# A change to a kernel

A Trainium2 kernel in Tile. Each change is traced through the code before it is run; then its result is given, and at the end why.

## The inputs

From the reference program:

~~~python
D_MODEL = 1024
BATCH = 1
SEQ = 1024
DEPTH = 2
DEC_BATCH = 8
DEC_SEQ = 1
PAST_LEN = 1024
PAGE_SIZE = 128
N_A_LAYERS = DEPTH // 2
N_B_LAYERS = DEPTH - N_A_LAYERS
CONV_WIDTH = 3
HEAD_DIM = 64
N_HEADS = D_MODEL // HEAD_DIM
N_KV_HEADS = N_HEADS // 4
GROUP = N_HEADS // N_KV_HEADS
WINDOW = 128
D_FF = -(-8 * D_MODEL // (3 * 256)) * 256
ROPE_THETA = 10000.0
EPS = 1e-6
kernel_name = "yoco_shortconv_swa_sink_decoder_step"
_drawn_inputs = setup_inputs
def setup_inputs(seed: int = 0) -> dict:
    key = jax.random.key(seed)
    ks = jax.random.split(key, 24)
    f32 = jnp.float32
    D = D_MODEL
    def nrm(k, shape, scale):
        return jax.random.normal(k, shape, f32) * scale
    def gain(k, shape):
        return 1.0 + 0.05 * jax.random.normal(k, shape, f32)
    return {
        "x_prompt": nrm(ks[0], (BATCH, SEQ, D), 1.0),
        "x_sample": nrm(ks[1], (DEC_BATCH, DEC_SEQ, D), 1.0),
        "cache_conv": nrm(ks[2], (N_A_LAYERS, DEC_BATCH, CONV_WIDTH - 1, D), 1.0),
        "cache_k": nrm(ks[3], (DEC_BATCH, WINDOW, N_KV_HEADS, HEAD_DIM), 1.0),
        "cache_v": nrm(ks[4], (DEC_BATCH, WINDOW, N_KV_HEADS, HEAD_DIM), 1.0),
        "norm_a": gain(ks[5], (N_A_LAYERS, D)),
        "w_in_a": nrm(ks[6], (N_A_LAYERS, D, 3 * D), D ** -0.5),
        "conv_w": nrm(ks[7], (N_A_LAYERS, CONV_WIDTH, D), CONV_WIDTH ** -0.5),
        "w_out_a": nrm(ks[8], (N_A_LAYERS, D, D), D ** -0.5),
        "norm_kv": gain(ks[9], (D,)),
        "w_kv": nrm(ks[10], (D, 2 * N_KV_HEADS * HEAD_DIM), D ** -0.5),
        "norm_b": gain(ks[11], (N_B_LAYERS, D)),
        "w_q": nrm(ks[12], (N_B_LAYERS, D, N_HEADS * HEAD_DIM), D ** -0.5),
        "w_o": nrm(ks[13], (N_B_LAYERS, N_HEADS * HEAD_DIM, D), (N_HEADS * HEAD_DIM) ** -0.5),
        "sinks": nrm(ks[14], (N_B_LAYERS, N_HEADS), 0.5),
        "norm_ffn": gain(ks[15], (DEPTH, D)),
        "w_gu": nrm(ks[16], (DEPTH, D, 2 * D_FF), D ** -0.5),
        "w_down": nrm(ks[17], (DEPTH, D_FF, D), D_FF ** -0.5),
        "norm_final": gain(ks[18], (D,)),
    }
def setup_inputs(seed=0):
    import zlib
    import numpy as np
    out = dict(_drawn_inputs(seed))
    spreads = {}
    factors = {'norm_b': 8.0, 'sinks': 30.143}
    for name, (base, spread) in spreads.items():
        noise = np.random.default_rng([zlib.crc32(name.encode()), seed]).standard_normal(out[name].shape)
        drawn = base * np.exp(spread * noise) if base else spread * noise
        out[name] = __import__('jax').numpy.asarray(drawn.astype(out[name].dtype))
    for name, factor in factors.items():
        out[name] = (out[name] * factor).astype(out[name].dtype)
    return out
~~~

## The kernel

This version passes the check below. Parts that the changes do not touch are left out, as marked.

~~~python
from contextlib import ExitStack
from functools import partial
import numpy as np
import concourse.bass as bass
import concourse.tile as tile
from concourse import mybir
from concourse._compat import with_exitstack
F32 = mybir.dt.float32
F32R = mybir.dt.float32r
I32 = mybir.dt.int32
AF = mybir.ActivationFunctionType
ALU = mybir.AluOpType
AX = mybir.AxisListType
P = 128
D = 1024
NC = D // P
SEQ = 1024
NS = 8
T = SEQ + NS
DFF = 2816
NJ = DFF // P
W = 128
NKV = 4
HD = 64
EPS = 1e-6
MAGIC = 1597463007.0
NEG = -3.0e38
TT = [(0, 384), (384, 768), (768, T)]
CONV_ROUNDS = [(0, 4), (4, 8)]
FFN_ROUNDS = [(0, 5), (5, 10), (10, 15), (15, 18), (18, 22)]
S_GAIN = 0
S_CONVW = 48
S_SINK = 72
S_SROW = 88
S_NEG = 89
S_N = 90
C_ID, C_ONE, C_MU, C_MC, C_MP = range(5)
@with_exitstack
def trunk_kernel(ctx, tc, A):
    nc = tc.nc
    V, S, G, PE, Q = nc.vector, nc.scalar, nc.gpsimd, nc.tensor, nc.sync
    const = ctx.enter_context(tc.tile_pool(name="const", bufs=1))
    nt = ctx.enter_context(tc.tile_pool(name="nt", bufs=2))
    wp = ctx.enter_context(tc.tile_pool(name="wp", bufs=3))
    dr = ctx.enter_context(tc.tile_pool(name="dr", bufs=1, space=bass.MemoryType.DRAM))
    x = const.tile([P, NC, T], F32, name="x")
    Hh = const.tile([P, NC, T], F32R, name="Hh")
    Hl = const.tile([P, NC, T], F32R, name="Hl")
    cst = const.tile([P, 5, P], F32, name="cst")
    sm = const.tile([P, S_N], F32, name="sm")
    inv = const.tile([P, T], F32, name="inv")
    inv_tok = const.tile([P, len(TT), 4], F32, name="inv_tok")
# ... lines 53 to 55 left out
    def bc(ap, n):
        return ap[:, None, :].broadcast_to([P, n, P])
    def gain(i, k):
        return sm[:, S_GAIN + i * NC + k : S_GAIN + i * NC + k + 1]
    def fetch(src, n):
        raw = wp.tile([P, 1024], F32, name="wraw", bufs=3)
        Q.dma_start(raw[:, :n], src)
        return raw
    def load_w(src, n, lo=V, rows=None, raw=None, parts=1):
        raw = fetch(src, n) if raw is None else raw
        wh = wp.tile([P, 1024], F32R, name="wh", bufs=4)
        wl = wp.tile([P, 1024], F32R, name="wl", bufs=4)
        if rows is not None:
            gi, k0, nk = rows
            g = sm[:, S_GAIN + gi * NC + k0 : S_GAIN + gi * NC + k0 + nk]
            r3 = raw[:, :n].rearrange("p (k c) -> p k c", k=nk)
            G.tensor_tensor(
                r3, r3, g[:, :, None].broadcast_to([P, nk, n // nk]), op=ALU.mult
            )
        for i in range(parts):
            c = slice(i * n // parts, (i + 1) * n // parts)
            S.activation(wh[:, c], raw[:, c], AF.Copy)
            lo.tensor_tensor(wl[:, c], raw[:, c], wh[:, c].bitcast(F32), op=ALU.subtract)
        return wh, wl
    pools = []
    def mm_tile():
        return pools[-1].tile([P, 512], F32, name="mm")
    pending = []
    def later(groups, fn):
        if groups:
            pending.append([groups, fn])
        else:
            fn()
    def tick():
        for p in pending:
            p[0] -= 1
        while pending and pending[0][0] <= 0:
            pending.pop(0)[1]()
    def mm3(out, wh, wl, col0, xs, part=None):
        n = len(xs)
        for i in range(n) if part is None else part:
            xh, xl = xs[i]
            c = slice(col0 + i * P, col0 + (i + 1) * P)
            PE.matmul(out, wh[:, c], xh, start=i == 0, stop=False)
            PE.matmul(out, wh[:, c], xl, start=False, stop=False)
            PE.matmul(out, wl[:, c], xh, start=False, stop=i == n - 1)
        if i == n - 1:
            tick()
    def h_chunks(a, b):
        return [(Hh[:, k, a:b], Hl[:, k, a:b]) for k in range(NC)]
    def split(hi, lo, src, eng=V):
        S.activation(hi, src, AF.Copy)
        eng.tensor_tensor(lo, src, hi.bitcast(F32), op=ALU.subtract)
    def new_acc():
        return nt.tile([P, 384], F32, name="acc")
    def sq_acc(acc, k, a, b, eng=None):
        w = b - a
        xc = x[:, k, a:b]
        sq = acc if k == 0 else nt.tile([P, 384], F32, name="sq")
        if eng is None:
            S.activation(sq[:, :w], xc, AF.Square)
        else:
            eng.tensor_tensor(sq[:, :w], xc, xc, op=ALU.mult)
        if k:
            G.tensor_tensor(acc[:, :w], acc[:, :w], sq[:, :w], op=ALU.add)
    def token_blocks(ti):
        w = TT[ti][1] - TT[ti][0]
        nb = w // P
        at = [(t * P, t * P, P) for t in range(nb)]
        if w % P:
            at.append((w - P, nb * P, w % P))
        return at
    def rms_tokens(acc, ti):
        at = token_blocks(ti)
        n = len(at)
        ps = mm_tile()
        for t, (o, _, _) in enumerate(at):
            PE.matmul(ps[:, t : t + 1], acc[:, o : o + P], ones[:, 0:1], start=True, stop=True)
        st = nt.tile([P, 2, 4], F32, name="nst", bufs=1)
        v, z = st[:, 0, :n], st[:, 1, :n]
        y = inv_tok[:, ti, :n]
        V.tensor_scalar(v, ps[:, :n], 1.0 / D, EPS, op0=ALU.mult, op1=ALU.add)
        V.tensor_scalar(
            y.bitcast(I32), v.bitcast(I32), -0.5, MAGIC, op0=ALU.mult, op1=ALU.add
        )
        for _ in range(3):
            V.tensor_tensor(z, y, y, op=ALU.mult)
            V.scalar_tensor_tensor(z, z, -0.5, v, op0=ALU.mult, op1=ALU.mult)
            V.scalar_tensor_tensor(y, z, 1.5, y, op0=ALU.add, op1=ALU.mult)
        dg = nt.tile([P, 384], F32, name="dg", bufs=1)
        for t, (_, c, m) in enumerate(at):
            V.tensor_scalar(
                dg[:, c : c + m], ident[:, P - m :], y[:, t : t + 1], None, op0=ALU.mult
            )
        return dg
    def spread(dg, ti):
        w = TT[ti][1] - TT[ti][0]
        ib = mm_tile()
        PE.matmul(ib[:, :w], ones, dg[:, :w], start=True, stop=True)
        return ib[:, :w]
    def stats(acc, ti, first, second, then=None):
        a, b = TT[ti]
        def one():
            dg = rms_tokens(acc, ti)
            def two():
                S.activation(inv[:, a:b], spread(dg, ti), AF.Copy)
                if then is not None:
                    then()
            later(second - first, two)
        later(first, one)
    def prep(k, a, b, gi):
        hi, lo, xc = Hh[:, k, a:b], Hl[:, k, a:b], x[:, k, a:b]
        if gi is None:
            split(hi, lo, xc)
        else:
            S.activation(hi, xc, AF.Copy, scale=gain(gi, k))
            V.scalar_tensor_tensor(
                lo, xc, gain(gi, k), hi.bitcast(F32), op0=ALU.mult, op1=ALU.subtract
            )
    def x_add(ps, m, a, b):
        V.tensor_tensor(x[:, m, a:b], ps, x[:, m, a:b], op=ALU.add)
    def down_round(hid, w_dram, nk, gi=None, after_tile=None):
        per = 8 // nk
        n = per * nk * P
        def unit(u):
            k = min(per, NC - u * per) * nk * P
            return load_w(w_dram[:, u * n : u * n + k], k)
        def part(w, m, a, b):
            ps = mm_tile()
            mm3(
                ps[:, : b - a], *w, (m % per) * nk * P,
                [(h[:, a:b], l[:, a:b]) for h, l in hid],
            )
            x_add(ps[:, : b - a], m, a, b)
        if after_tile is None:
            for m in range(NC):
                if m % per == 0:
                    w = unit(m // per)
                for a, b in TT:
                    part(w, m, a, b)
            return
        units = [unit(u) for u in range(-(-NC // per))]
        for ti, (a, b) in enumerate(TT):
            acc = new_acc()
            for m in range(NC):
                part(units[m // per], m, a, b)
                sq_acc(acc, m, a, b)
                if gi != "final":
                    prep(m, a, b, gi)
            after_tile(acc, ti)
    def conv_mixer():
        with tc.tile_pool(name="cv", bufs=2) as cv:
            us = cv.tile([P, NC, NS], F32, name="us", bufs=1)
            upre = cv.tile([P, 2, NS], F32, name="upre", bufs=1)
            ulast = cv.tile([P, NC, 2], F32, name="ulast", bufs=1)
            inv2 = cv.tile([P, T], F32, name="inv2", bufs=1)
            raw0 = start()
            cw = lambda i, j: sm[:, S_CONVW + i * 3 + j : S_CONVW + i * 3 + j + 1]
            cc = cv.tile([P, NC, 2, NS], F32, name="cin", bufs=1)
            Q.dma_start(cc, A["cconv"])
            def gate(cv, i, ti, pcxb, ub, hh, hl):
# ... lines 217 to 223 left out
                c = cv.tile([P, 384], F32, name="cc")
                V.tensor_tensor(c[:, :w], pc[:, :w], inv2[:, a:b], op=ALU.mult)
                V.tensor_tensor(ub[:, 2 + a : 2 + pb], px[:, :pw], c[:, :pw], op=ALU.mult)
                y = cv.tile([P, 384], F32, name="cy")
# ... lines 228 to 251 left out
            for i in range(NC):
# ... lines 253 to 259 left out
                ub = cv.tile([P, 2 + SEQ], F32, name="ub")
                G.memset(ub[:, 0:2], 0.0)
                hh = cv.tile([P, T], F32R, name="chh", bufs=4)
                hl = cv.tile([P, T], F32R, name="chl", bufs=4)
                for ti, (a, b) in enumerate(TT):
# ... lines 265 to 279 left out
                    else:
                        ev()
                hid.append((hh, hl))
                r0, r1 = CONV_ROUNDS[rnd]
                if i == r1 - 1:
                    after = None
                    if i == NC - 1:
                        after = lambda acc, ti: stats(acc, ti, 2, 4 if ti == 2 else 8)
                    down_round(hid, A[f"w_out{rnd}"], r1 - r0, 1, after)
                    hid = []
                    rnd += 1
            Q.dma_start(A["o_cp"], ulast)
            Q.dma_start(A["o_cs"], us)
    def ffn(layer, gi, after):
        with tc.tile_pool(name=f"ff{layer}", bufs=2) as ff:
            hid = []
            rnd = 0
            wg = A[f"w_gu{layer}"]
            for j in range(NJ):
                ug = load_w(wg[:, (2 * j) * 1024 : (2 * j + 1) * 1024], 1024)
                uu = load_w(wg[:, (2 * j + 1) * 1024 : (2 * j + 2) * 1024], 1024)
                hh = ff.tile([P, T], F32R, name="fhh", bufs=5)
                hl = ff.tile([P, T], F32R, name="fhl", bufs=5)
                for a, b in TT:
                    w = b - a
                    xs = h_chunks(a, b)
                    pg = mm_tile()
                    mm3(pg[:, :w], *ug, 0, xs)
                    sg = ff.tile([P, 384], F32, name="sg")
                    V.tensor_tensor(sg[:, :w], pg[:, :w], inv[:, a:b], op=ALU.mult)
                    S.activation(sg[:, :w], sg[:, :w], AF.Silu)
                    pu = mm_tile()
                    mm3(pu[:, :w], *uu, 0, xs)
                    h = ff.tile([P, 384], F32, name="fh")
                    V.tensor_tensor(h[:, :w], pu[:, :w], sg[:, :w], op=ALU.mult)
                    V.tensor_tensor(h[:, :w], h[:, :w], inv[:, a:b], op=ALU.mult)
                    split(hh[:, a:b], hl[:, a:b], h[:, :w])
                hid.append((hh, hl))
                r0, r1 = FFN_ROUNDS[rnd]
                if j == r1 - 1:
                    last = rnd == len(FFN_ROUNDS) - 1
                    down_round(
                        hid, A[f"w_down{layer}_{rnd}"], r1 - r0, gi,
                        after if last else None,
                    )
                    hid = []
                    rnd += 1
    def attention():
        qd = dr.tile([NKV, 2, 2, 32, 4, T], F32, name="qd")
        kd = dr.tile([2, 2, 32, NKV, T], F32, name="kd")
        with tc.tile_pool(name="at", bufs=1) as at:
            k2 = at.tile([P, NKV, SEQ], F32R, name="k2")
            with tc.tile_pool(name="ro", bufs=1) as ro:
                rotary_projections(ro, qd, kd, k2)
            first_psum.close()
            vt = {}
            with (
                tc.tile_pool(name="psa", bufs=3, space=bass.MemoryType.PSUM) as psp,
                tc.tile_pool(name="psb", bufs=1, space=bass.MemoryType.PSUM) as ps2,
                tc.tile_pool(name="bl", bufs=1) as bl,
            ):
                pools.append(psp)
                attend(ps2, at, bl, qd, kd, k2, vt)
    def rotary_projections(ro, qd, kd, k2):
        rope = ro.tile([P, 2, T], F32, name="rope")
        Q.dma_start(rope, A["rope"])
        def rope_pair(wa, wb, a, b, q_scale, first=False):
# ... lines 347 to 352 left out
            m = [ro.tile([P, 384], F32, name=f"rm{i}")[:, :w] for i in range(4)]
# ... lines 354 to 363 left out
            st = ro.tile([P, 4, 384], F32R, name="stg", bufs=2)[:, :, :w]
# ... lines 365 to 406 left out
    def attend(ps2, at, bl, qd, kd, k2, vt):
# ... lines 408 to 411 left out
        def value_rows(name, c0):
            ps = mm_tile()
            for k in range(NC):
                wh, wl = wv[k // 4]
                c = slice((k % 4) * 256, (k % 4 + 1) * 256)
                hh, hl = Hh[:, k, c0 : c0 + P], Hl[:, k, c0 : c0 + P]
                PE.matmul(ps[:, :256], hh, wh[:, c], start=k == 0, stop=False)
                PE.matmul(ps[:, :256], hl, wh[:, c], start=False, stop=False)
                PE.matmul(ps[:, :256], hh, wl[:, c], start=False, stop=k == NC - 1)
            vt[name] = at.tile([P, 256], F32, name=f"vt{name}")
            tok = inv_tok[:, 2, 2:3] if name == "s" else inv_tok[:, name // 3, name % 3 : name % 3 + 1]
            S.activation(vt[name], ps[:, :256], AF.Copy, scale=tok)
            if name == 7:
                Q.dma_start(A["o_vp"], vt[7])
            if name == "s":
                Q.dma_start(A["o_vn"], vt["s"][P - NS : P])
        def softmax_rows(comb, n):
            st = bl.tile([P, 3, 4], F32, name="st", bufs=3)
# ... lines 430 to 442 left out
        def new_comb():
            return bl.tile([P, 4, W + 1], F32, name="comb", bufs=3)
        class Block:
            def __init__(self, g, i):
                self.g, self.i = g, i
            def load(self):
                self.q = []
                t0 = self.i * W
                for hl in range(2):
                    t = bl.tile([P, 4, W], F32R, name=f"q{hl}", bufs=3)
                    for dup in range(2):
                        Q.dma_start(
                            t[64 * dup : 64 * dup + 64].bitcast(F32),
                            qd[self.g, hl, :, :, :, t0 : t0 + W].rearrange(
                                "ab d h t -> (ab d) h t"
                            ),
                        )
                    self.q.append(t)
            def scores(self):
                g, i = self.g, self.i
                sc = ps2.tile([P, 4, 256], F32, name="sc")
# ... lines 464 to 484 left out
            def turn(self):
                pt = ps2.tile([P, 4, W], F32, name="pt")
                for s in range(4):
                    PE.transpose(pt[:, s, :], self.comb[:, s, 0:W], ident)
                pc = bl.tile([P, 4, W], F32, name="pc", bufs=2)
                V.tensor_tensor(pc, pt, bc(cst[:, C_MC, :], 4), op=ALU.mult)
                self.pv = [(vt[self.i], pc)]
                if self.i:
                    pu = bl.tile([P, 4, W], F32, name="pu", bufs=2)
                    V.tensor_tensor(pu, pt, bc(cst[:, C_MP, :], 4), op=ALU.mult)
                    self.pv.append((vt[self.i - 1], pu))
            def values(self):
                g, t0 = self.g, self.i * W
                po = ps2.tile([P, 4, W], F32, name="po", bufs=2)
# ... lines 499 to 506 left out
        class Samples:
            def load(self):
                q0 = bl.tile([P, 2, 2, 8, NS], F32, name="qs")
                kn = bl.tile([P, 2, 2, NS], F32, name="kn")
                G.memset(q0, 0.0)
                for hl in range(2):
                    for g in range(NKV):
                        r = slice(64 * (g % 2), 64 * (g % 2) + 64)
                        Q.dma_start(
                            q0[r, hl, g // 2, 4 * (g % 2) : 4 * (g % 2) + 4, :],
                            qd[g, hl, :, :, :, SEQ:T].rearrange("ab d h t -> (ab d) h t"),
                        )
                    for par in range(2):
                        Q.dma_start(
                            kn[64 * par : 64 * par + 64, hl],
                            kd[hl, :, :, par::2, SEQ:T].rearrange("ab d g t -> (ab d) g t"),
                        )
                G.tensor_tensor(q0[:, 0], q0[:, 0], q0[:, 1], op=ALU.add)
                G.tensor_tensor(kn[:, 0], kn[:, 0], kn[:, 1], op=ALU.add)
                self.q = q0
                self.kc = []
                for h in range(2):
                    t = wp.tile([P, 4, 2, W], F32, name="wraw", bufs=3)
                    Q.dma_start(t, A["kcT"][:, 4 * h : 4 * h + 4])
                    G.tensor_copy(
                        t[:, :, :, W - 1],
                        kn[:, 0, :, 4 * h : 4 * h + 4].rearrange("p g n -> p n g"),
                    )
                    self.kc.append(t)
            def scores(self):
# ... lines 537 to 544 left out
                ss = nt.tile([P, P], F32, name="sq")
                S.activation(ss, sT[:, :P], AF.Copy)
                sc = ps2.tile([P, 4, 256], F32, name="sc")
# ... lines 548 to 552 left out
            def turn(self):
                pt = ps2.tile([P, 4, W], F32, name="pt")
                PE.transpose(pt[:, 0, :], self.comb[:, 0, 0:W], ident)
                self.pT = nt.tile([P, P], F32, name="sq")
                S.activation(self.pT, pt[:, 0, :], AF.Copy)
                self.vc = []
                for h in range(2):
                    t = wp.tile([P, 4, 256], F32, name="wraw", bufs=3)
# ... lines 561 to 565 left out
            def values(self):
                po = ps2.tile([P, 4, W], F32, name="po", bufs=2).rearrange("p a b -> p (a b)")
# ... lines 568 to 575 left out
                for g in range(NKV):
                    pr, par = g // 2, g % 2
                    r = slice(64 * par, 64 * par + 64)
                    split(
                        Hh[r, 4 * pr : 4 * pr + 4, SEQ:T], Hl[r, 4 * pr : 4 * pr + 4, SEQ:T],
                        po[r, pr, 4 * par : 4 * par + 4, :],
                    )
        def out_projection(ti):
            a, b = TT[ti]
            w = b - a
            acc = new_acc()
            xs = h_chunks(a, b)
            for m in range(NC):
                u = load_w(A["w_o"][:, m * 1024 : (m + 1) * 1024], 1024, lo=G)
                ps = mm_tile()
                for part in (range(0, 4), range(4, 8)):
                    mm3(ps[:, :w], *u, 0, xs, part)
                    yield
                x_add(ps[:, :w], m, a, b)
                sq_acc(acc, m, a, b)
            for m in range(NC):
                prep(m, a, b, 4)
            stats(acc, ti, 2, 4)
        def value_steps():
            for i in list(range(8)) + ["s"]:
                value_rows(i, T - W if i == "s" else i * W)
                yield
        fill = value_steps()
        left = 9
        def fill_in(n):
            nonlocal left
            for _ in range(n):
                next(fill, None)
                left -= 1
        work = []
        ends = []
        for a, b in TT:
            blocks = [Block(g, i) for i in range(a // W, min(b, SEQ) // W) for g in range(NKV)]
            if b == T:
                blocks.insert(2, Samples())
            work += blocks
            ends.append(len(work))
        for wk in work[:3]:
            wk.load()
        fill_in(3)
        work[0].scores()
# ... lines 622 to 624 left out
        ti = 0
        for i in range(len(work) + 1):
# ... lines 627 to 635 left out
            if i == ends[ti]:
                for _ in fill:
                    pass
                fill = out_projection(ti)
                left = 16
                ti += 1
        for _ in fill:
            pass
    def start():
        a, b = TT[0]
        warm = nt.tile([P, 2, 4], F32, name="nst", bufs=1)
        G.memset(warm, 0.0)
        S.activation(warm, warm, AF.Square)
        Q.dma_start(sm, A["small"])
        raw = [wp.tile([P, 1024], F32, name="wraw", bufs=3) for _ in range(3)]
        for k in range(NC):
            Q.dma_start(x[:, k, a:b], A["xT"][:, k, a:b])
            if k in (0, 2):
                c = slice(256 * k, 256 * k + 512)
                Q.dma_start(raw[0][:, c], A["w_in"][:, c])
            if k == 5:
                Q.dma_start(raw[1], A["w_in"][:, 1024:2048])
        Q.dma_start(raw[2], A["w_in"][:, 2048:3072])
        Q.dma_start(cst, A["cst"])
        for a, b in TT[1:]:
            Q.dma_start(x[:, :, a:b], A["xT"][:, :, a:b])
        return raw
    first_psum = ExitStack()
    pools.append(
        first_psum.enter_context(
            tc.tile_pool(name="ps1", bufs=8, space=bass.MemoryType.PSUM)
        )
    )
    conv_mixer()
    ffn(0, None, lambda acc, ti: stats(acc, ti, 2, 4 if ti == 2 else 8))
    attention()
    with tc.tile_pool(name="ps3", bufs=8, space=bass.MemoryType.PSUM) as psp:
        pools.append(psp)
        def final(acc, ti):
            a, b = TT[ti]
            last = b == T
            def one():
                dg = rms_tokens(acc, ti)
                if last:
                    while pending:
                        pending.pop(0)[1]()
                later(0 if last else 2 + ti, partial(two, dg))
            def two(dg):
                iv = spread(dg, ti)
                S.activation(inv[:, a:b], iv, AF.Copy)
                for n in range(4):
                    later(0 if last else n + ti, partial(scale, iv, 2 * n))
            def scale(iv, k0):
                for k in (k0, k0 + 1):
                    y = x[:, k, a:b]
                    if k in ((1, 4, 7), (), (4, 5))[ti]:
                        G.tensor_tensor(y, y, inv[:, a:b], op=ALU.mult)
                        S.activation(y, y, AF.Copy, scale=gain(5, k))
                    else:
                        V.scalar_tensor_tensor(
                            y, y, gain(5, k), iv, op0=ALU.mult, op1=ALU.mult
                        )
                Q.dma_start(A["o_y"][:, k0 : k0 + 2, a:b], x[:, k0 : k0 + 2, a:b])
            later(0 if last else 2, one)
        ffn(1, "final", final)
        Q.dma_start(A["o_ks"], A["cache_k"])
        Q.dma_start(A["o_vs"], A["cache_v"])
        Q.dma_start(A["o_c0"], A["cache_c"])
def _units(w, cols, nk, k0=0):
    return [
        w[(k0 + k) * P : (k0 + k + 1) * P, c] for c in cols for k in range(nk)
    ]
def _pack(parts):
    return np.ascontiguousarray(np.concatenate(parts, axis=1))
def _chunk_cols(m):
    return slice(m * P, (m + 1) * P)
def _prepare(i):
# ... lines 713 to 727 left out
    small.append(np.tile(sk, NS).reshape(P, 1))
# ... lines 729 to 748 left out
    chunks = [_chunk_cols(m) for m in range(NC)]
    for r, (r0, r1) in enumerate(CONV_ROUNDS):
        a[f"w_out{r}"] = _pack(_units(f["w_out_a"][0], chunks, r1 - r0, r0))
    for l in range(2):
        a[f"w_gu{l}"] = _pack(
            _units(
                f["w_gu"][l],
                [_chunk_cols(s * NJ + jj) for jj in range(NJ) for s in range(2)],
                NC,
            )
        )
        for r, (r0, r1) in enumerate(FFN_ROUNDS):
            a[f"w_down{l}_{r}"] = _pack(_units(f["w_down"][l], chunks, r1 - r0, r0))
    wk, wv = f["w_kv"][:, : NKV * HD], f["w_kv"][:, NKV * HD :]
    kcols = np.arange(NKV * HD).reshape(NKV, 2, 32).transpose(1, 2, 0).reshape(2, P)
    a["w_k"] = _pack(_units(wk, list(kcols), NC))
    a["w_v"] = _pack(_units(wv, [slice(0, 256)], NC))
    qc = np.arange(D).reshape(NKV, 4, 2, 32).transpose(0, 2, 3, 1)
# ... lines 767 to 783 left out
_OUTS = {
# ... lines 785 to 795 left out
def kernel(**inputs):
# ... lines 797 to 800 left out
    A = {
        n: nc.dram_tensor(n, v.shape, mybir.dt.from_np(v.dtype), kind="ExternalInput").ap()
        for n, v in arrays.items()
    }
    for n, s in _OUTS.items():
        A[n] = nc.dram_tensor(n, s, F32, kind="ExternalOutput").ap()
# ... lines 807 to 813 left out
    def heads(t):
        n = t.shape[-1]
        return np.asarray(t).reshape(32, NKV, 2, n).transpose(3, 1, 2, 0).reshape(n, NKV, HD)
# ... lines 817 to 827 left out
~~~

## The check

Each version is built for the chip and then run in the instruction-level simulator with its race detector on. The run must end, and the outputs must be finite and agree with the reference within bounds. A version can fail by a data race, a semaphore race, a deadlock, NaN or inf, wrong values, a read of memory that it has not written, or a refusal by the build. The simulator fills memory that was never written with NaN and refuses most reads of bytes that still belong to an earlier tile. Tile gives a tile its slot at its first write; tiles of one tag take their slots in the order in which the code first writes them, while other ready work may be reordered; a deadlock over slots is found when the kernel is built.

## Change 1, to the kernel above

~~~diff
--- before.py
+++ after.py
@@ -26,8 +26,13 @@
 MAGIC = 1597463007.0
 NEG = -3.0e38
 TT = [(0, 384), (384, 768), (768, T)]
+TH = T // 2
+TS = TH // 2
+FT = [(i * TS, (i + 1) * TS) for i in range(4)]
+NP = NJ // 2
 CONV_ROUNDS = [(0, 4), (4, 8)]
-FFN_ROUNDS = [(0, 5), (5, 10), (10, 15), (15, 18), (18, 22)]
+HID = [c for m in range(NP) for c in (m, m + NP)]
+FFN_ROUNDS = [(0, 4), (4, 8), (8, 12), (12, 16), (16, 18), (18, 22)]
 S_GAIN = 0
 S_CONVW = 48
 S_SINK = 72
@@ -43,6 +48,8 @@
     nt = ctx.enter_context(tc.tile_pool(name="nt", bufs=2))
     wp = ctx.enter_context(tc.tile_pool(name="wp", bufs=3))
     dr = ctx.enter_context(tc.tile_pool(name="dr", bufs=1, space=bass.MemoryType.DRAM))
+    xd = dr.tile([P, NC, T], F32, name="xd")
+    hd = dr.tile([NJ, P, 2, T], F32, name="hd")
     x = const.tile([P, NC, T], F32, name="x")
     Hh = const.tile([P, NC, T], F32R, name="Hh")
     Hl = const.tile([P, NC, T], F32R, name="Hl")
@@ -79,7 +86,10 @@
         return wh, wl
     pools = []
     def mm_tile():
-        return pools[-1].tile([P, 512], F32, name="mm")
+        pool, pairs = pools[-1]
+        if pairs:
+            return pool.tile([P, 2, 512], F32, name="mm2")[:, 0]
+        return pool.tile([P, 512], F32, name="mm")
     pending = []
     def later(groups, fn):
         if groups:
@@ -118,22 +128,21 @@
             eng.tensor_tensor(sq[:, :w], xc, xc, op=ALU.mult)
         if k:
             G.tensor_tensor(acc[:, :w], acc[:, :w], sq[:, :w], op=ALU.add)
-    def token_blocks(ti):
-        w = TT[ti][1] - TT[ti][0]
+    def token_blocks(w):
         nb = w // P
         at = [(t * P, t * P, P) for t in range(nb)]
         if w % P:
             at.append((w - P, nb * P, w % P))
         return at
-    def rms_tokens(acc, ti):
-        at = token_blocks(ti)
+    def rms_tokens(acc, w, y):
+        at = token_blocks(w)
         n = len(at)
         ps = mm_tile()
         for t, (o, _, _) in enumerate(at):
             PE.matmul(ps[:, t : t + 1], acc[:, o : o + P], ones[:, 0:1], start=True, stop=True)
-        st = nt.tile([P, 2, 4], F32, name="nst", bufs=1)
+        st = nt.tile([P, 3, 4], F32, name="nst", bufs=1)
         v, z = st[:, 0, :n], st[:, 1, :n]
-        y = inv_tok[:, ti, :n]
+        y = st[:, 2, :n] if y is None else y[:, :n]
         V.tensor_scalar(v, ps[:, :n], 1.0 / D, EPS, op0=ALU.mult, op1=ALU.add)
         V.tensor_scalar(
             y.bitcast(I32), v.bitcast(I32), -0.5, MAGIC, op0=ALU.mult, op1=ALU.add
@@ -148,17 +157,16 @@
                 dg[:, c : c + m], ident[:, P - m :], y[:, t : t + 1], None, op0=ALU.mult
             )
         return dg
-    def spread(dg, ti):
-        w = TT[ti][1] - TT[ti][0]
+    def spread(dg, w):
         ib = mm_tile()
         PE.matmul(ib[:, :w], ones, dg[:, :w], start=True, stop=True)
         return ib[:, :w]
     def stats(acc, ti, first, second, then=None):
         a, b = TT[ti]
         def one():
-            dg = rms_tokens(acc, ti)
+            dg = rms_tokens(acc, b - a, inv_tok[:, ti])
             def two():
-                S.activation(inv[:, a:b], spread(dg, ti), AF.Copy)
+                S.activation(inv[:, a:b], spread(dg, b - a), AF.Copy)
                 if then is not None:
                     then()
             later(second - first, two)
@@ -174,7 +182,48 @@
             )
     def x_add(ps, m, a, b):
         V.tensor_tensor(x[:, m, a:b], ps, x[:, m, a:b], op=ALU.add)
-    def down_round(hid, w_dram, nk, gi=None, after_tile=None):
+    k0, k1 = slice(0, 4), slice(4, 8)
+    extra = {}
+    owed = []
+    def extra_splits(s):
+        a0, b0 = FT[s]
+        a1, b1 = FT[2 + s]
+        for e, src in enumerate((x[:, k1, a1:b1], x[:, k0, a1:b1], x[:, k1, a0:b0])):
+            split(extra["h"][:, e, :, a0:b0], extra["l"][:, e, :, a0:b0], src)
+    def ffn_operands(ti):
+        s = ti % 2
+        a0, b0 = FT[s]
+        a1, b1 = FT[2 + s]
+        if ti < 2:
+            for k in (k0, k1):
+                split(Hh[:, k, a0:b0], Hl[:, k, a0:b0], x[:, k, a0:b0])
+            return
+        b11, b12, b21, b22 = (x[:, k, c] for k in (k0, k1) for c in (slice(a0, b0), slice(a1, b1)))
+        split(Hh[:, k1, a1:b1], Hl[:, k1, a1:b1], b22)
+        V.tensor_tensor(b11, b12, b11, op=ALU.subtract)
+        split(Hh[:, k0, a1:b1], Hl[:, k0, a1:b1], b11)
+        G.tensor_tensor(b12, b22, b12, op=ALU.subtract)
+        V.tensor_tensor(b22, b22, b11, op=ALU.subtract)
+        G.tensor_tensor(b21, b21, b22, op=ALU.subtract)
+        if extra:
+            extra_splits(s)
+        else:
+            owed.append(s)
+    def ffn_tile(acc, ti, gi, first, second):
+        a, b = FT[ti]
+        Q.dma_start(xd[:, :, a:b], x[:, :, a:b])
+        def one():
+            dg = rms_tokens(acc, b - a, None)
+            def two():
+                iv = spread(dg, b - a)
+                for k in range(NC):
+                    V.scalar_tensor_tensor(
+                        x[:, k, a:b], x[:, k, a:b], gain(gi, k), iv, op0=ALU.mult, op1=ALU.mult
+                    )
+                ffn_operands(ti)
+            later(second - first, two)
+        later(first, one)
+    def down_round(hid, w_dram, nk, gi=None, after_tile=None, tiles=TT):
         per = 8 // nk
         n = per * nk * P
         def unit(u):
@@ -195,12 +244,13 @@
                     part(w, m, a, b)
             return
         units = [unit(u) for u in range(-(-NC // per))]
-        for ti, (a, b) in enumerate(TT):
+        for ti in (0, 2, 1, 3) if tiles is FT else range(len(tiles)):
+            a, b = tiles[ti]
             acc = new_acc()
             for m in range(NC):
                 part(units[m // per], m, a, b)
                 sq_acc(acc, m, a, b)
-                if gi != "final":
+                if gi not in ("ffn", "final"):
                     prep(m, a, b, gi)
             after_tile(acc, ti)
     def conv_mixer():
@@ -282,64 +332,239 @@
                 hid.append((hh, hl))
                 r0, r1 = CONV_ROUNDS[rnd]
                 if i == r1 - 1:
-                    after = None
+                    after, tiles = None, TT
                     if i == NC - 1:
-                        after = lambda acc, ti: stats(acc, ti, 2, 4 if ti == 2 else 8)
-                    down_round(hid, A[f"w_out{rnd}"], r1 - r0, 1, after)
+                        tiles = FT
+                        after = lambda acc, ti: ffn_tile(acc, ti, 1, 2, 5)
+                    down_round(hid, A[f"w_out{rnd}"], r1 - r0, "ffn", after, tiles)
                     hid = []
                     rnd += 1
             Q.dma_start(A["o_cp"], ulast)
             Q.dma_start(A["o_cs"], us)
-    def ffn(layer, gi, after):
-        with tc.tile_pool(name=f"ff{layer}", bufs=2) as ff:
-            hid = []
-            rnd = 0
-            wg = A[f"w_gu{layer}"]
-            for j in range(NJ):
-                ug = load_w(wg[:, (2 * j) * 1024 : (2 * j + 1) * 1024], 1024)
-                uu = load_w(wg[:, (2 * j + 1) * 1024 : (2 * j + 2) * 1024], 1024)
-                hh = ff.tile([P, T], F32R, name="fhh", bufs=5)
-                hl = ff.tile([P, T], F32R, name="fhl", bufs=5)
-                for a, b in TT:
-                    w = b - a
-                    xs = h_chunks(a, b)
-                    pg = mm_tile()
-                    mm3(pg[:, :w], *ug, 0, xs)
-                    sg = ff.tile([P, 384], F32, name="sg")
-                    V.tensor_tensor(sg[:, :w], pg[:, :w], inv[:, a:b], op=ALU.mult)
-                    S.activation(sg[:, :w], sg[:, :w], AF.Silu)
-                    pu = mm_tile()
-                    mm3(pu[:, :w], *uu, 0, xs)
-                    h = ff.tile([P, 384], F32, name="fh")
-                    V.tensor_tensor(h[:, :w], pu[:, :w], sg[:, :w], op=ALU.mult)
-                    V.tensor_tensor(h[:, :w], h[:, :w], inv[:, a:b], op=ALU.mult)
-                    split(hh[:, a:b], hl[:, a:b], h[:, :w])
-                hid.append((hh, hl))
-                r0, r1 = FFN_ROUNDS[rnd]
-                if j == r1 - 1:
-                    last = rnd == len(FFN_ROUNDS) - 1
-                    down_round(
-                        hid, A[f"w_down{layer}_{rnd}"], r1 - r0, gi,
-                        after if last else None,
-                    )
-                    hid = []
-                    rnd += 1
-    def attention():
+    def pair_units(w_dram, own):
+        def load(n):
+            w = w_dram[:, n * 2048 : (n + 1) * 2048]
+            r1, r2 = fetch(w[:, 0:1024], 1024), fetch(w[:, 1024:2048], 1024)
+            if own(n) is None:
+                r3 = wp.tile([P, 1024], F32, name="wraw", bufs=3)
+                s1, s4 = r3[:, 0:512], r3[:, 512:1024]
+            else:
+                s1, s4 = own(n)
+            a11, a21 = r1[:, 0:512], r1[:, 512:1024]
+            a12, a22 = r2[:, 0:512], r2[:, 512:1024]
+            tiles = []
+            out = []
+            def parts(src):
+                if len(out) % 2 == 0:
+                    tiles.append(
+                        (
+                            wp.tile([P, 1024], F32R, name="wh", bufs=4),
+                            wp.tile([P, 1024], F32R, name="wl", bufs=4),
+                        )
+                    )
+                c = slice(512 * (len(out) % 2), 512 * (len(out) % 2) + 512)
+                wh, wl = tiles[-1][0][:, c], tiles[-1][1][:, c]
+                split(wh, wl, src)
+                out.append((wh, wl))
+            G.tensor_tensor(s1, a21, a22, op=ALU.add)
+            parts(a11)
+            G.tensor_tensor(a21, a11, a21, op=ALU.subtract)
+            parts(s1)
+            G.tensor_tensor(a11, s1, a11, op=ALU.subtract)
+            parts(a11)
+            G.tensor_tensor(s4, a12, a11, op=ALU.subtract)
+            parts(s4)
+            parts(a21)
+            parts(a12)
+            parts(a22)
+            return dict(zip((1, 5, 6, 3, 7, 2, 4), out))
+        return load
+    def gate_up(layer, ff):
+        def tmp(i):
+            return x[:, i // 2, (i % 2) * TH : (i % 2 + 1) * TH].rearrange(
+                "p (s c) -> p s c", s=2
+            )
+        def col(t, i):
+            return t[:, i * TH : (i + 1) * TH].rearrange("p (s c) -> p s c", s=2)
+        p1, p5 = col(inv, 0), col(inv, 1)
+        us = ff.tile([P, 2 * TH], F32, name="u23", bufs=1)
+        u2, u3 = col(us, 0), col(us, 1)
+        sg = {q: tmp(8 + i) for i, q in enumerate((11, 12, 21, 22))}
+        hi = {q: tmp(2 * i) for i, q in enumerate((11, 12, 21, 22))}
+        hv = {q: tmp(2 * i + 1) for i, q in enumerate((11, 12, 21, 22))}
+        def own(n):
+            if n < 2:
+                return None
+            k = 6 + n % 2
+            return x[:, k, 0:512], x[:, k, TH : TH + 512]
+        load = pair_units(A[f"w_gu{layer}"], own)
+        eh, el = extra["h"], extra["l"]
+        def operand(p, k, s):
+            c0, c1 = slice(*FT[s]), slice(*FT[2 + s])
+            if p in (1, 2, 3, 5):
+                k += 4 * (p in (2, 3))
+                c = c0 if p in (1, 2) else c1
+                return Hh[:, k, c], Hl[:, k, c]
+            e = (6, 7, 4).index(p)
+            return eh[:, e, k, c0], el[:, e, k, c0]
+        def group(ps, w, p, s, first):
+            wh, wl = w[p]
+            for k in range(4):
+                xh, xl = operand(p, k, s)
+                c = slice(k * P, (k + 1) * P)
+                for i, (lhs, rhs) in enumerate(((wh, xh), (wh, xl), (wl, xh))):
+                    PE.matmul(
+                        ps[:, s, :TS], lhs[:, c], rhs, start=first and k == 0 and i == 0,
+                        stop=k == 3 and i == 2, skip_group_check=not first,
+                    )
+            tick()
+        def finish(m, q, s):
+            S.activation(hi[q][:, s].bitcast(F32R), hv[q][:, s], AF.Copy)
+            V.tensor_tensor(
+                hv[q][:, s].bitcast(F32R), hv[q][:, s], hi[q][:, s], op=ALU.subtract
+            )
+            if s.stop == 2:
+                k = (11, 12, 21, 22).index(q)
+                c = slice(TH * (q % 2 == 0), TH * (q % 2 == 0) + TH)
+                Q.dma_start(
+                    hd[2 * m + (q > 20), :, :, c],
+                    x[:, k, :].rearrange("p (h c) -> p h c", h=2),
+                )
+        def gate_step(p, banks, s, m):
+            X, Y, Z = (b[:, s, :TS] for b in banks)
+            if p == 1:
+                S.activation(p1[:, s], X, AF.Copy)
+            elif p == 5:
+                S.activation(p5[:, s], Y, AF.Copy)
+            elif p == 6:
+                S.activation(u2[:, s], X, AF.Copy)
+            elif p == 3:
+                V.tensor_tensor(sg[12][:, s], Y, u2[:, s], op=ALU.add)
+                S.activation(sg[12][:, s], sg[12][:, s], AF.Silu)
+            elif p == 7:
+                S.activation(u3[:, s], X, AF.Copy)
+                G.tensor_tensor(sg[22][:, s], u3[:, s], p5[:, s], op=ALU.add)
+                S.activation(sg[22][:, s], sg[22][:, s], AF.Silu)
+            elif p == 2:
+                V.tensor_tensor(sg[11][:, s], Z, p1[:, s], op=ALU.add)
+                S.activation(sg[11][:, s], sg[11][:, s], AF.Silu)
+            else:
+                S.activation(sg[21][:, s], X, AF.Silu)
+        def up_step(p, banks, s, m):
+            X, Y, Z = (b[:, s, :TS] for b in banks)
+            if p == 1:
+                S.activation(p1[:, s], X, AF.Copy)
+            elif p == 5:
+                S.activation(p5[:, s], Y, AF.Copy)
+            elif p == 6:
+                S.activation(u2[:, s], X, AF.Copy)
+            elif p == 3:
+                V.tensor_tensor(hv[12][:, s], Y, u2[:, s], op=ALU.add)
+                V.tensor_tensor(hv[12][:, s], hv[12][:, s], sg[12][:, s], op=ALU.mult)
+                finish(m, 12, s)
+            elif p == 7:
+                S.activation(u3[:, s], X, AF.Copy)
+                G.tensor_tensor(hv[22][:, s], u3[:, s], p5[:, s], op=ALU.add)
+                G.tensor_tensor(hv[22][:, s], hv[22][:, s], sg[22][:, s], op=ALU.mult)
+                finish(m, 22, s)
+            elif p == 2:
+                V.tensor_tensor(hv[11][:, s], Z, p1[:, s], op=ALU.add)
+                V.tensor_tensor(hv[11][:, s], hv[11][:, s], sg[11][:, s], op=ALU.mult)
+                finish(m, 11, s)
+            else:
+                V.tensor_tensor(hv[21][:, s], X, sg[21][:, s], op=ALU.mult)
+                finish(m, 21, s)
+        bank = {1: 0, 6: 0, 7: 0, 4: 0, 5: 1, 3: 1, 2: 2}
+        for n in range(2 * NP):
+            m, step = n // 2, up_step if n % 2 else gate_step
+            w = load(n)
+            banks = [pools[-1][0].tile([P, 2, 512], F32, name="mm2") for _ in range(3)]
+            for subs in ((0,), (1,)) if n == 0 else ((0, 1),):
+                for p in (1, 2, 5, 3, 6, 7, 4) if n == 0 else (1, 5, 6, 3, 7, 2, 4):
+                    for s in subs:
+                        group(banks[bank[p]], w, p, s, p in (1, 2, 5))
+                    step(p, banks, slice(subs[0], subs[-1] + 1), m)
+    def ffn(layer, gi, after, lead=None):
+        with ExitStack() as es:
+            ff = es.enter_context(tc.tile_pool(name=f"ff{layer}", bufs=1, reuse_waits="tile"))
+            for n in "hl":
+                extra[n] = ff.tile([P, 3, 4, TH], F32R, name=f"ex{n}")
+            while owed:
+                extra_splits(owed.pop(0))
+            pools.append(
+                (
+                    es.enter_context(
+                        tc.tile_pool(
+                            name=f"pf{layer}", bufs=4, space=bass.MemoryType.PSUM,
+                            reuse_waits="tile",
+                        )
+                    ),
+                    True,
+                )
+            )
+            if lead is not None:
+                lead()
+            gate_up(layer, ff)
+            extra.clear()
+            pools.pop()
+        for k in range(NC):
+            Q.dma_start(x[:, k], xd[:, k])
+        psum = ExitStack()
+        psp = psum.enter_context(
+            tc.tile_pool(
+                name=f"pd{layer}", bufs=8, space=bass.MemoryType.PSUM, reuse_waits="tile"
+            )
+        )
+        pools.append((psp, False))
+        with tc.tile_pool(name=f"fd{layer}", bufs=1, reuse_waits="tile") as fd:
+            for r, (r0, r1) in enumerate(FFN_ROUNDS):
+                last = r == len(FFN_ROUNDS) - 1
+                hid = []
+                for j in range(r0, r1):
+                    if last:
+                        h = fd.tile([P, T], F32R, name=f"hh{j - r0}")
+                        l = fd.tile([P, T], F32R, name=f"hl{j - r0}")
+                    else:
+                        k = 4 * (r % 2) + j - r0
+                        h, l = Hh[:, k], Hl[:, k]
+                    Q.dma_start(h.bitcast(F32), hd[j, :, 0])
+                    Q.dma_start(l.bitcast(F32), hd[j, :, 1])
+                    hid.append((h, l))
+                down_round(hid, A[f"w_down{layer}_{r}"], r1 - r0, gi, after if last else None)
+        return psum
+    def out_projection(ti):
+        a, b = FT[ti]
+        w = b - a
+        acc = new_acc()
+        xs = h_chunks(a, b)
+        for m in range(NC):
+            u = load_w(A["w_o"][:, m * 1024 : (m + 1) * 1024], 1024, lo=G)
+            ps = mm_tile()
+            for part in (range(0, 4), range(4, 8)):
+                mm3(ps[:, :w], *u, 0, xs, part)
+                yield
+            x_add(ps[:, :w], m, a, b)
+            sq_acc(acc, m, a, b)
+        ffn_tile(acc, ti, 4, 2, 4)
+    def attention(psum):
         qd = dr.tile([NKV, 2, 2, 32, 4, T], F32, name="qd")
         kd = dr.tile([2, 2, 32, NKV, T], F32, name="kd")
         with tc.tile_pool(name="at", bufs=1) as at:
             k2 = at.tile([P, NKV, SEQ], F32R, name="k2")
             with tc.tile_pool(name="ro", bufs=1) as ro:
                 rotary_projections(ro, qd, kd, k2)
-            first_psum.close()
+            psum.close()
+            pools.pop()
             vt = {}
             with (
                 tc.tile_pool(name="psa", bufs=3, space=bass.MemoryType.PSUM) as psp,
                 tc.tile_pool(name="psb", bufs=1, space=bass.MemoryType.PSUM) as ps2,
                 tc.tile_pool(name="bl", bufs=1) as bl,
             ):
-                pools.append(psp)
-                attend(ps2, at, bl, qd, kd, k2, vt)
+                pools.append((psp, False))
+                rest = attend(ps2, at, bl, qd, kd, k2, vt)
+                pools.pop()
+        return rest
     def rotary_projections(ro, qd, kd, k2):
         rope = ro.tile([P, 2, T], F32, name="rope")
         Q.dma_start(rope, A["rope"])
@@ -580,22 +805,6 @@
                         Hh[r, 4 * pr : 4 * pr + 4, SEQ:T], Hl[r, 4 * pr : 4 * pr + 4, SEQ:T],
                         po[r, pr, 4 * par : 4 * par + 4, :],
                     )
-        def out_projection(ti):
-            a, b = TT[ti]
-            w = b - a
-            acc = new_acc()
-            xs = h_chunks(a, b)
-            for m in range(NC):
-                u = load_w(A["w_o"][:, m * 1024 : (m + 1) * 1024], 1024, lo=G)
-                ps = mm_tile()
-                for part in (range(0, 4), range(4, 8)):
-                    mm3(ps[:, :w], *u, 0, xs, part)
-                    yield
-                x_add(ps[:, :w], m, a, b)
-                sq_acc(acc, m, a, b)
-            for m in range(NC):
-                prep(m, a, b, 4)
-            stats(acc, ti, 2, 4)
         def value_steps():
             for i in list(range(8)) + ["s"]:
                 value_rows(i, T - W if i == "s" else i * W)
@@ -607,14 +816,9 @@
             for _ in range(n):
                 next(fill, None)
                 left -= 1
-        work = []
-        ends = []
-        for a, b in TT:
-            blocks = [Block(g, i) for i in range(a // W, min(b, SEQ) // W) for g in range(NKV)]
-            if b == T:
-                blocks.insert(2, Samples())
-            work += blocks
-            ends.append(len(work))
+        work = [Block(g, i) for i in range(SEQ // W) for g in range(NKV)]
+        work.insert(26, Samples())
+        ends = [12, 20, 29, len(work)]
         for wk in work[:3]:
             wk.load()
         fill_in(3)
@@ -639,8 +843,7 @@
                 fill = out_projection(ti)
                 left = 16
                 ti += 1
-        for _ in fill:
-            pass
+        return fill
     def start():
         a, b = TT[0]
         warm = nt.tile([P, 2, 4], F32, name="nst", bufs=1)
@@ -660,50 +863,54 @@
         for a, b in TT[1:]:
             Q.dma_start(x[:, :, a:b], A["xT"][:, :, a:b])
         return raw
-    first_psum = ExitStack()
-    pools.append(
-        first_psum.enter_context(
-            tc.tile_pool(name="ps1", bufs=8, space=bass.MemoryType.PSUM)
-        )
-    )
-    conv_mixer()
-    ffn(0, None, lambda acc, ti: stats(acc, ti, 2, 4 if ti == 2 else 8))
-    attention()
-    with tc.tile_pool(name="ps3", bufs=8, space=bass.MemoryType.PSUM) as psp:
-        pools.append(psp)
-        def final(acc, ti):
-            a, b = TT[ti]
-            last = b == T
-            def one():
-                dg = rms_tokens(acc, ti)
-                if last:
-                    while pending:
-                        pending.pop(0)[1]()
-                later(0 if last else 2 + ti, partial(two, dg))
-            def two(dg):
-                iv = spread(dg, ti)
-                S.activation(inv[:, a:b], iv, AF.Copy)
-                for n in range(4):
-                    later(0 if last else n + ti, partial(scale, iv, 2 * n))
-            def scale(iv, k0):
-                for k in (k0, k0 + 1):
-                    y = x[:, k, a:b]
-                    if k in ((1, 4, 7), (), (4, 5))[ti]:
-                        G.tensor_tensor(y, y, inv[:, a:b], op=ALU.mult)
-                        S.activation(y, y, AF.Copy, scale=gain(5, k))
-                    else:
-                        V.scalar_tensor_tensor(
-                            y, y, gain(5, k), iv, op0=ALU.mult, op1=ALU.mult
-                        )
-                Q.dma_start(A["o_y"][:, k0 : k0 + 2, a:b], x[:, k0 : k0 + 2, a:b])
-            later(0 if last else 2, one)
-        ffn(1, "final", final)
-        Q.dma_start(A["o_ks"], A["cache_k"])
-        Q.dma_start(A["o_vs"], A["cache_v"])
-        Q.dma_start(A["o_c0"], A["cache_c"])
+    def final(acc, ti):
+        a, b = TT[ti]
+        last = b == T
+        def one():
+            dg = rms_tokens(acc, b - a, inv_tok[:, ti])
+            if last:
+                while pending:
+                    pending.pop(0)[1]()
+            later(0 if last else 2 + ti, partial(two, dg))
+        def two(dg):
+            iv = spread(dg, b - a)
+            S.activation(inv[:, a:b], iv, AF.Copy)
+            for n in range(4):
+                later(0 if last else n + ti, partial(scale, iv, 2 * n))
+        def scale(iv, k0):
+            for k in (k0, k0 + 1):
+                y = x[:, k, a:b]
+                if k in ((1, 4, 7), (), (4, 5))[ti]:
+                    G.tensor_tensor(y, y, inv[:, a:b], op=ALU.mult)
+                    S.activation(y, y, AF.Copy, scale=gain(5, k))
+                else:
+                    V.scalar_tensor_tensor(
+                        y, y, gain(5, k), iv, op0=ALU.mult, op1=ALU.mult
+                    )
+            Q.dma_start(A["o_y"][:, k0 : k0 + 2, a:b], x[:, k0 : k0 + 2, a:b])
+        later(0 if last else 2, one)
+    def finish_tile(rest):
+        for _ in rest:
+            pass
+    with tc.tile_pool(name="ps1", bufs=8, space=bass.MemoryType.PSUM) as psp:
+        pools.append((psp, False))
+        conv_mixer()
+        pools.pop()
+    psum = ffn(0, None, lambda acc, ti: stats(acc, ti, 2, 4 if ti == 2 else 8))
+    rest = attention(psum)
+    psum = ffn(1, "final", final, partial(finish_tile, rest))
+    psum.close()
+    Q.dma_start(A["o_ks"], A["cache_k"])
+    Q.dma_start(A["o_vs"], A["cache_v"])
+    Q.dma_start(A["o_c0"], A["cache_c"])
 def _units(w, cols, nk, k0=0):
     return [
         w[(k0 + k) * P : (k0 + k + 1) * P, c] for c in cols for k in range(nk)
+    ]
+def _quarters(w, pairs):
+    return [
+        w[(4 * h + k) * P : (4 * h + k + 1) * P, _chunk_cols(m)]
+        for pair in pairs for h in range(2) for m in pair for k in range(4)
     ]
 def _pack(parts):
     return np.ascontiguousarray(np.concatenate(parts, axis=1))
@@ -751,14 +958,11 @@
         a[f"w_out{r}"] = _pack(_units(f["w_out_a"][0], chunks, r1 - r0, r0))
     for l in range(2):
         a[f"w_gu{l}"] = _pack(
-            _units(
-                f["w_gu"][l],
-                [_chunk_cols(s * NJ + jj) for jj in range(NJ) for s in range(2)],
-                NC,
-            )
+            _quarters(f["w_gu"][l], [(s * NJ + m, s * NJ + m + NP) for m in range(NP) for s in range(2)])
         )
+        down = f["w_down"][l].reshape(NJ, P, D)[HID].reshape(DFF, D)
         for r, (r0, r1) in enumerate(FFN_ROUNDS):
-            a[f"w_down{l}_{r}"] = _pack(_units(f["w_down"][l], chunks, r1 - r0, r0))
+            a[f"w_down{l}_{r}"] = _pack(_units(down, chunks, r1 - r0, r0))
     wk, wv = f["w_kv"][:, : NKV * HD], f["w_kv"][:, NKV * HD :]
     kcols = np.arange(NKV * HD).reshape(NKV, 2, 32).transpose(1, 2, 0).reshape(2, P)
     a["w_k"] = _pack(_units(wk, list(kcols), NC))
~~~

### Trace

1. Hunks in order.
   - Constants: TH=516, TS=258, four FT tiles (0,258), (258,516), (516,774), (774,1032), NP=11, six FFN_ROUNDS, HID.
   - DRAM tiles xd and hd.
   - `mm_tile` takes (pool, pairs), tag mm2 of two banks.
   - `token_blocks`, `rms_tokens` and `spread` take a width; `nst` grows to [P,3,4].
   - New `extra_splits`, `ffn_operands`, `ffn_tile`.
   - `down_round` takes tiles in the order 0,2,1,3 for FT.
   - The conv mixer ends in `ffn_tile`.
   - `ffn` is replaced by `pair_units`, `gate_up`, a reload of x from xd, and down rounds from hd.
   - `out_projection` moves out of `attend`; its last tile runs as `lead` in ffn 1.
   - `work` and `ends` are spelled out; the PSUM pools are rearranged.
   - `_quarters` packs w_gu; w_down is permuted by HID.

2. Do the widths fit? w=258 gives nb=2 and a remainder of 2: `at.append((w - P, nb * P, w % P))` is (130, 256, 2). `acc[:, 130:258]` is inside 384, `ident[:, P - m :]` has two columns, and dg columns 256:258 receive them. Three statistics fit in `nst`. Sound.

3. Is the seven-product algebra right? `_quarters` puts h=0 first, so r1 holds a11, a21 and r2 holds a12, a22. The loads give S1=a21+a22, S3=a11-a21, S2=S1-a11, S4=a12-S2, zipped to products (1,5,6,3,7,2,4) = a11, S1, S2, S4, S3, a12, a22. On the x side, b11 becomes T1=B12-B11, b12 becomes T3=B22-B12, b22 becomes T2=B22-T1, and b21 becomes B21-T2, minus the usual T4. `e = (6, 7, 4).index(p)` picks T2, T3, -T4 in the order `extra_splits` writes them. With the sign absorbed, C21=P1+P6+P7+P4'. The algebra agrees.

4. Who writes the operands before the first group? In layer 0 the tile order is 0,2,1,3. Tile 3 still has `one` and `two` pending after the conv mixer; `group` calls `tick()`, so they run after groups 2 and 5 of n=0. Those groups have s=0 only (`((0,), (1,)) if n == 0`), and tile 3 serves s=1. For s=0, `owed` holds 0 and `extra_splits(owed.pop(0))` runs on entry to `ffn`. Operands are in place.

5. Do the temporaries in x overwrite live data? `tmp(8..11)` covers x chunks 4 and 5. For s=0 they touch FT[0] and FT[2] columns, already split into Hh and extra and saved to xd. Columns of s=1 are untouched until the second pass, after tile 3's `two`. `own(n)` begins using chunks 6 and 7 at n=2. No clash.

6. PSUM slots: mm2 has bufs=4 of two banks, all eight. In n=0, X, Z, the `rms_tokens` tile and Y are first written in that order; the spread tile then needs the slot of the statistics tile, whose only reader is the V `tensor_scalar`. With slots drawn from a free pool this proceeds. Each s has its own 2 KiB bank, so `start` for s=1 does not clear s=0's bits, as the Trainium skill's PSUM page confines that clear to one bank.

7. Weight slots: seven halves make four wh and four wl tiles, matching bufs=4. wraw needs r1, r2 and r3 for n<2, matching 3. Each set is released before the next unit must finish. No cycle appears.

8. SBUF during ffn, in bytes: x, Hh, Hl 99072; cst 2560; sm 360; inv 4128; inv_tok 48; nt 3072+3072+1536+48=7728; wp 11×4096=45056; ex tiles 49536; us 4128. The sum is 212616, against about 208 KiB on the skill's SBUF page. It fits by about 200 bytes before any padding; lines 53 to 55 are not shown, so nothing is rested on this.

9. Now the order of steps for each n. For n≥1 the order is `(1, 5, 6, 3, 7, 2, 4)`:
   - p=1 copies X into p1.
   - p=5 copies Y into p5.
   - p=6 copies X into u2.
   - p=3 runs `V.tensor_tensor(sg[12][:, s], Y, u2[:, s], op=ALU.add)`. u2 was written one step before.
   - p=7 writes u3 and reads u3, p5.
   - p=2 reads Z and p1.
   - p=4 reads X.

   For the middle trip n=10 and the last, n=21, every read follows its write.

10. For n=0 the order is `(1, 2, 5, 3, 6, 7, 4)`. By hand with s=0:
   - p=1 writes p1[:,0].
   - p=2 reads Z and p1[:,0], both written.
   - p=5 writes p5[:,0].
   - p=3 reads Y and `u2[:, 0:1]`.
   - p=6 only afterwards runs `S.activation(u2[:, s], X, AF.Copy)`.

   Has anything else written u2? It is `col(us, 0)`, and `us = ff.tile([P, 2 * TH], F32, name="u23", bufs=1)` is created in this call of `gate_up`. Its writers are the p=6 and p=7 branches alone; no memset or DMA names it. The first access of that tile in program order is therefore a read.

11. Could scheduling rescue it? Tile takes dependencies in traced order, so the p=6 write is ordered after the p=3 read and not before. The bytes are unwritten or belonged to tiles of the closed conv pools. The second pass, s=1, repeats it: p=6 of s=0 wrote only the s=0 slice of u2. Even with the read allowed, C12 would lack P1+P6. The fault recurs in ffn 1, whose pool makes a new us.

12. Remaining places. `finish` writes hd when `s.stop == 2`; for slice(0,2) or slice(1,2) that holds, and n=1 uses slice(0,2). HID interleaves m and m+11, matching `hd[2 * m + (q > 20)]`. `ends = [12, 20, 29, 33]` covers tokens 384, 640, 896 and all, enough for FT ends 258, 516, 774 and 1032. The pacing lines of `attend` are left out and not judged. `pools` pushes and pops balance.

13. Weighing: the algebra, slots and operand timing hold. One fault is certain on every schedule: the n=0 order puts product 3 ahead of product 6, so u2 is read before anything writes it. It arises at the first unit of ffn 0. NaN in later values would only follow from that read. The forecast is failure by a read of memory never written or still holding another tile's data.

Verdict before the run: it reads memory that it has not written, or goes out of bounds (chance of passing: 3 in 100).

### Result

The version read memory that it had not written, or went out of bounds.

~~~text
RuntimeError: Attempt to read data for sbuf tensor u23_3636 (id: 257) accessed memory that's potentially conflicting with
  - cy_2844 (line 277, id: 202)
~~~

## Trying a fix

Steps 10 and 11 found it. The message's `u23_3636`, id 257, is `us`, read as `u2` at product 3; `cy_2844`, line 277, id 202, is the conv pool's earlier tile on those bytes. Moving product 6 ahead of product 3 supplies the missing write.

~~~diff
--- before.py
+++ after.py
@@ -481,5 +481,5 @@
             banks = [pools[-1][0].tile([P, 2, 512], F32, name="mm2") for _ in range(3)]
             for subs in ((0,), (1,)) if n == 0 else ((0, 1),):
-                for p in (1, 2, 5, 3, 6, 7, 4) if n == 0 else (1, 5, 6, 3, 7, 2, 4):
+                for p in (1, 2, 5, 6, 3, 7, 4) if n == 0 else (1, 5, 6, 3, 7, 2, 4):
                     for s in subs:
                         group(banks[bank[p]], w, p, s, p in (1, 2, 5))
~~~

Each half of `u2` is now written by product 6 before product 3 reads it, in both passes and both layers. Bank X still holds P1 plus P6 at that copy. Product 6 for s=0 needs only operands split on entry or in `lead`, and s=1 still follows tile 3's `two`. Bank and weight tile counts stay the same. The remaining risk is a later fault, in the reload or the down rounds, that the early stop hid. Chance of passing: 88 in 100.

The patched version passed the check.

The pass confirms that product 6 before product 3 closes the refused read, with reload and down rounds sound in the simulator; the patched version was not run on a chip. The patch cures the fault. It gives up only the first unit's placing of product 3 ahead of product 6; product 2 still comes early. The order for later units already had 6 before 3, so no other place needs mending.

## Why change 1 failed

The deciding rule is in the stated check: most reads of bytes that still belong to an earlier tile are refused, and a new tile holds nothing until its own first write. Before the change, `ffn` wrote `sg` from `pg` just ahead of the Silu that read it, so no saved partial sum depended on a product order.

A chip would be harmed (not run): by the code, stale bytes would stand in for P1+P6 in the first gate tile's quadrant 12.

The trace in hindsight. One remark in step 12 is false: the pushes and pops of `pools` do not balance, since the entry that `ffn(1, ...)` appends for its down rounds is never popped; nothing takes a tile from the list after those rounds and their pending work, so this does no harm. Steps 10 and 11 decided it and hold. Step 11 offered two owners for the bytes, unwritten or from closed conv pools; the message settles the second. Step 8's sum of 212616 bytes recounts, and the build evidently found room. The pass of the patched version bears out, in the simulator, steps 3, 6 and 7 on the algebra and the slots. The recurrence in ffn 1 stands in the code but was not reached in the failing run.

To carry over. When one trip of a loop gets its own product order, run that trip by hand and check that each step's saved partial sum is written before the step that reads it.
